# A change to a kernel

A Trainium2 kernel in raw Bass. Each change is traced through the code before it is run; then its result is given, and at the end why.

## The inputs

From the reference program:

~~~python
D_MODEL = 1024
BATCH = 1
SEQ = 128
DEPTH = 1
DEC_BATCH = 1
DEC_SEQ = 512
PAST_LEN = 128
GRID_W = 64
N_DIFF_HEADS = 4
DIFF_HEAD_DIM = 64
ATT_WIDTH = N_DIFF_HEADS * 2 * DIFF_HEAD_DIM
N_FOURIER_GROUPS = 4
FOURIER_GROUP_DIM = 128
FOURIER_WIDTH = N_FOURIER_GROUPS * FOURIER_GROUP_DIM
MIX_WIDTH = ATT_WIDTH + FOURIER_WIDTH
IN_WIDTH = 3 * ATT_WIDTH + FOURIER_WIDTH
ROPE_BASE = 10000.0
Q_BLOCK = 128
N_PEER_HEADS = 8
PEER_KEY_DIM = 256
N_KEYS = 128
N_EXPERTS = N_KEYS * N_KEYS
PEER_TOPK = 16
TOKEN_BLOCK = 128
EPS = 1e-6
kernel_name = "hybrid_diffattn_fnet_peer_dit_step"
_drawn_inputs = setup_inputs
def setup_inputs(seed: int = 0) -> dict:
    key = jax.random.key(seed)
    ks = jax.random.split(key, 24)
    f32 = jnp.float32
    nrm = lambda k, shp, sc: jax.random.normal(k, shp, f32) * sc
    D = D_MODEL
    cshape = (DEC_BATCH, DEPTH, PAST_LEN, N_DIFF_HEADS, 2 * DIFF_HEAD_DIM)
    return {
        "x_prompt": nrm(ks[0], (BATCH, SEQ, D), 1.0),
        "x_sample": nrm(ks[1], (DEC_BATCH, DEC_SEQ, D), 1.0),
        "cache_k": nrm(ks[2], cshape, 1.0),
        "cache_v": nrm(ks[3], cshape, 1.0),
        "c": nrm(ks[4], (DEC_BATCH, D), 1.0),
        "c_ctx": nrm(ks[5], (D,), 1.0),
        "w_mod": nrm(ks[6], (DEPTH, D, 6 * D), D ** -0.5),
        "b_mod": nrm(ks[7], (DEPTH, 6 * D), 0.01),
        "norm1_g": 1.0 + nrm(ks[8], (DEPTH, D), 0.05),
        "w_in": nrm(ks[9], (DEPTH, D, IN_WIDTH), D ** -0.5),
        "lam_q1": nrm(ks[10], (DEPTH, DIFF_HEAD_DIM), 0.1),
        "lam_k1": nrm(ks[11], (DEPTH, DIFF_HEAD_DIM), 0.1),
        "lam_q2": nrm(ks[12], (DEPTH, DIFF_HEAD_DIM), 0.1),
        "lam_k2": nrm(ks[13], (DEPTH, DIFF_HEAD_DIM), 0.1),
        "subln_g": 1.0 + nrm(ks[14], (DEPTH, 2 * DIFF_HEAD_DIM), 0.05),
        "w_fourier": nrm(ks[15], (DEPTH, N_FOURIER_GROUPS, FOURIER_GROUP_DIM, FOURIER_GROUP_DIM), FOURIER_GROUP_DIM ** -0.5),
        "w_out": nrm(ks[16], (DEPTH, MIX_WIDTH, D), MIX_WIDTH ** -0.5),
        "norm2_g": 1.0 + nrm(ks[17], (DEPTH, D), 0.05),
        "w_query": nrm(ks[18], (DEPTH, D, N_PEER_HEADS * PEER_KEY_DIM), D ** -0.5),
        "sub_keys": nrm(ks[19], (DEPTH, N_PEER_HEADS, 2, N_KEYS, PEER_KEY_DIM // 2), (PEER_KEY_DIM // 2) ** -0.5),
        "expert_u": nrm(ks[20], (DEPTH, N_EXPERTS, D), D ** -0.5),
        "expert_v": nrm(ks[21], (DEPTH, N_EXPERTS, D), 0.5),
        "final_g": 1.0 + nrm(ks[22], (D,), 0.05),
    }
def setup_inputs(seed=0):
    import zlib
    import numpy as np
    out = dict(_drawn_inputs(seed))
    spreads = {}
    factors = {'lam_q1': 5.712}
    for name, (base, spread) in spreads.items():
        noise = np.random.default_rng([zlib.crc32(name.encode()), seed]).standard_normal(out[name].shape)
        drawn = base * np.exp(spread * noise) if base else spread * noise
        out[name] = __import__('jax').numpy.asarray(drawn.astype(out[name].dtype))
    for name, factor in factors.items():
        out[name] = (out[name] * factor).astype(out[name].dtype)
    return out
~~~

## The kernel

This version passes the check below. Parts that the changes do not touch are left out, as marked.

~~~python
import math
from contextlib import ExitStack
import numpy as np
import concourse.bass as bass
from concourse import mybir
ds = bass.ds
P = 128
D = 1024
KD = D // P
NBLK = 5
NSMP = 4
H = 4
DH = 64
NC = 512
HC = NC // 2
# ... lines 16 to 20 left out
PH = 8
TOPK = 16
NCAND = 80
NKEY = 128
SLOTS = PH * TOPK
LAM_INIT = 0.8 - 0.6 * math.exp(-0.3 * 0)
EPS = 1e-6
NEG = -3.0e38
WRING = 3
NB1 = NKEY
NDEN = 3
# ... lines 32 to 37 stand in the diff
ORDER = (1, 2, 3, 4, 0)
FIN = (4, 0, 1, 2, 3)
QUAD = 4
QUADS = P // QUAD
HALFQ = QUADS // 2
HT2 = NBLK * P // 2
QJOBS = PH * 4
GROUPS = PH * NBLK // 2
SPAN = 32
SPANQ = SPAN // QUAD
GCUT = (0, 8, PAIRS)
TWICE = PAIRS // 2
# ... lines 50 to 54 left out
def chunk_order():
# ... lines 56 to 59 left out
    return {name: i for i, name in enumerate(order)}
# ... lines 61 to 105 left out
def program(nc, xall, condT, w_mod, b_mod, norm1_g, w_in, lam4, subln_g, w_fourier, w_out, norm2_g,
# ... lines 107 to 112 left out
    with ctx:
        def sb(name, shape, dt=f32):
            return ctx.enter_context(nc.sbuf_tensor(name, shape, dt))
        def sem(name):
            return ctx.enter_context(nc.semaphore(name))
        ident = sb("ident", [P, P])
# ... lines 119 to 129 left out
        idx = sb("idx", [P, 2, SLOTS], u32)
        idxn = sb("idxn", [P, 2, RR], u32)
        gates = sb("gates", [P, 2, SLOTS])
        dots = sb("dots", [P, 2, SLOTS])
        sel = sb("sel", [P, 2, SLOTS])
        gsum = sb("gsum", [P, 2, PH])
        rhs_more = sb("rhs_more", [P, QUAD, NKEY])
        XO, G2O, MO, BO, WO, CO = 0, 5120, 7168, 13312, 18432, 35840
        ARENA = 51200
        with ExitStack() as over:
            def laid(name, shape, dt):
                return over.enter_context(nc.sbuf_tensor(name, shape, dt))
# ... lines 142 to 162 left out
        def cutout(lo, n, rows=slice(0, P)):
            return arena[rows, lo:lo + n] if lo < WO else arena_w[rows, lo - WO:lo - WO + n]
        X = cutout(XO, 5120).rearrange("p (b d) -> p b d", b=NBLK)
        fstage = cutout(XO + 2560, 2048).rearrange("p (r m n) -> p r m n", r=2, m=2)
        Wt = cutout(XO, 1280).rearrange("p (r n) -> p r n", r=2)
        probs = cutout(XO + 1280, 2560).rearrange("p (r m n) -> p r m n", r=2, m=2)
        junk = cutout(BO, D)
        chunk = cutout(WO, WRING * KD * NC).rearrange("p (r k n) -> p r k n", r=WRING, k=KD)
        H1 = X
        H2 = [cutout(BO, D)] + [cutout(WO + (MOD_CH + IN_CH) % WRING * KD * NC + b * D, D) for b in range(NSMP - 1)]
        H2.append(cutout(CO + 14336, D))
        mixT = cutout(WO + WRING * KD * NC, 5120).rearrange("p (k t) -> p k t", k=KD)
        G2 = cutout(G2O, 2048).rearrange("p (c d) -> p c d", c=2)
        M = cutout(MO, 6144).rearrange("p (c w d) -> p c w d", c=2, w=3)
        SC2, SH2, G1 = range(3)
        qT2 = cutout(MO, 4 * NBLK * P).rearrange("p (i j t) -> p i j t", i=2, j=2)
        keys = cutout(MO + 4 * NBLK * P, 2048).rearrange("p (g n) -> p g n", g=16)
        wq_in = [cutout(CO + 10240, KD * NC).rearrange("p (k n) -> p k n", k=KD)] + [chunk[:, r] for r in (0, 2, 1)]
        wq_hi = [wq_hi_even, wq_hi_odd] * 2
        wq_lo = [wq_lo_first[:, :, :]] + [w_lo[:, r] for r in (0, 2, 1)]
        gbuf = cutout(WO, NKEY * P).rearrange("p (c i t) -> p c i t", c=2, t=HB)
        lhs1 = [cutout(lo + w * 512, 512).rearrange("p (t n) -> p t n", t=QUAD)
# ... lines 185 to 191 stand in the diff
        pos = cutout(XO + 2560, 640).bitcast(u32).rearrange("p (b h j) -> p b h j", b=NBLK, h=PH)
        cand = cutout(XO + 3200, 2 * NCAND).rearrange("p (h n) -> p h n", h=2)
        cand2 = cutout(XO + 3360, 2 * NCAND).rearrange("p (h n) -> p h n", h=2)
        rest = cutout(XO + 3520, 512).rearrange("p (i j n) -> p i j n", i=2, j=2)
        idxf = cutout(XO + 3520, 128).bitcast(bf16).rearrange("p (w j h) -> p w j h", h=PH, w=2)
        ranks = cutout(XO + 3648, 128).bitcast(bf16).rearrange("p (w n) -> p w n", w=2)
        far, rowf, colf, lowf = [cutout(XO + lo, 64).bitcast(bf16) for lo in (3776, 3840, 3904, 3968)]
        posb = cutout(XO + 4032, 128).bitcast(u32).rearrange("p (h j) -> p h j", h=PH)
# ... lines 200 to 206 stand in the diff
        n2high = cutout(WO + 16384 + 5 * P, P // 2).bitcast(bf16)
        def by_rank(t):
            return t.rearrange("p h j -> p j h")
        def spread(t):
            return t.rearrange("p (j h) -> p j h", h=PH)
        accS = cutout(XO, 2 * D).rearrange("p (s d) -> p s d", s=2)
        h2row = (H2[4], H2[0])
        V_in = cutout(BO + 1024, 2 * D).rearrange("p (j d) -> p j d", j=2)
        rows_under = sb("rows_under", [P, 6, D])
        late = sb("late", [P, (NBLK + 1) * D])
# ... lines 217 to 223 left out
        V_hi, V_lo = [[t[:, :, lo:lo + P] for lo in (0, P + TD)] for t in (hT_hi, hT_lo)]
        rowr = [rows_under[:, r, :] for r in range(6)] + [cutout(BO + 3072 + r * D, D) for r in range(2)]
# ... lines 226 to 252 left out
        gates_d = nc.dram_tensor("gates_scratch", (PAIRS, P, 2 * NDEN, 2, HB), f32, kind="Internal").ap()
        ps = ctx.enter_context(nc.psum_tensor("ps", [P, 8, NC], f32))
        s_x = sem("s_x"); s_cond = sem("s_cond"); s_const = sem("s_const"); s_bmod = sem("s_bmod")
        s_gbc = sem("s_gbc"); s_kc = sem("s_kc"); s_vc = sem("s_vc"); s_rope = sem("s_rope")
        s_dft = sem("s_dft"); s_wq = [sem(f"s_wq{i}") for i in range(4)]; s_keys = sem("s_keys"); s_fing = sem("s_fing")
        s_chunk = [sem(f"s_chunk{i}") for i in range(WRING)]
        s_chunk_used = sem("s_chunk_used")
        s_xr = [sem(f"s_xr{b}") for b in range(NBLK)]
        s_out = sem("s_out")
        s_set = sem("s_set"); s_exps = sem("s_exps"); s_sil = sem("s_sil")
        s_lamsum = sem("s_lamsum"); s_lamexp = sem("s_lamexp"); s_lam = sem("s_lam")
        s_fill1 = sem("s_fill1"); s_hthi = sem("s_hthi"); s_whi = sem("s_whi"); s_wlo = sem("s_wlo"); s_wused = sem("s_wused"); s_act1 = sem("s_act1"); s_dve1 = sem("s_dve1")
        s_rows = sem("s_rows"); s_bc = sem("s_bc")
        s_sq1 = sem("s_sq1"); s_var1 = sem("s_var1"); s_rstd1 = sem("s_rstd1"); s_h1 = sem("s_h1"); s_mod2 = sem("s_mod2")
        s_dftr = sem("s_dftr"); s_fly = sem("s_fly")
        s_scores = sem("s_scores"); s_amax = sem("s_amax"); s_exp = sem("s_exp"); s_w = sem("s_w")
        s_wT = sem("s_wT"); s_wTc = sem("s_wTc"); s_pv = sem("s_pv"); s_praw = sem("s_praw"); s_asq = sem("s_asq"); s_avar = sem("s_avar")
        s_arstd = sem("s_arstd"); s_att = sem("s_att"); s_attT = sem("s_attT"); s_mix = sem("s_mix")
        s_fill2 = sem("s_fill2"); s_h2hi = sem("s_h2hi"); s_dve2 = sem("s_dve2")
        s_qhi = sem("s_qhi"); s_qlo = sem("s_qlo"); s_qlop = sem("s_qlop"); s_qfill = sem("s_qfill"); s_qev = sem("s_qev"); s_score = sem("s_score"); s_taken = sem("s_taken")
        s_x1 = sem("s_x1"); s_sq2 = sem("s_sq2"); s_var2 = sem("s_var2"); s_rstd2 = sem("s_rstd2"); s_h2 = sem("s_h2")
# ... lines 274 to 280 stand in the diff
        s_vin = [sem(f"s_vin{i}") for i in range(2)]
        s_gin = [sem(f"s_gin{i}") for i in range(2)]
        s_uhi = sem("s_uhi"); s_ulo = sem("s_ulo"); s_vhi = sem("s_vhi"); s_vlo = sem("s_vlo")
        s_a = sem("s_a"); s_ge = sem("s_ge"); s_c = sem("s_c"); s_chi = sem("s_chi"); s_clo = sem("s_clo")
        s_v = sem("s_v")
        s_row = [sem(f"s_row{i}") for i in range(RR)]
        s_used = sem("s_used"); s_gelu = sem("s_gelu"); s_coef = sem("s_coef")
        s_x2 = sem("s_x2"); s_sq3 = sem("s_sq3"); s_var3 = sem("s_var3"); s_rstd3 = sem("s_rstd3"); s_y = sem("s_y")
        s_step = sem("s_step"); s_setp = sem("s_setp")
        CHUNK = chunk_order()
        DFT_C = MOD_CH + IN_CH
# ... lines 292 to 308 left out
        def _(sp):
            for i in range(CHUNKS):
# ... lines 311 to 314 left out
                if i < DFT_C:
                    kind, at = list(CHUNK)[i]
                    c = at if kind == "mod" else [IN_COL[x] for x in ("k", "q", "v", "f")][at]
                    src = (w_mod_v if kind == "mod" else w_in_v)[:, :, c * NC:(c + 1) * NC]
                elif i == DFT_C:
                    src = dft_seq_d[:, :, 0, :]
                else:
                    c = i - OUT_C
                    src = w_out_v[:, :, c * NC:(c + 1) * NC]
                sp.dma_start(dftS if i == DFT_C else chunk[:, i % WRING], src).then_inc(s_chunk[i % WRING], 16)
# ... lines 325 to 357 left out
            sp.wait_ge(s_score, PH * NBLK)
# ... lines 359 to 361 left out
            for b in range(1, NDEN + 1):
                for half in range(2):
                    sp.wait_ge(s_gev, QUADS * (b - 1) + QUADS // 2 * (half + 1))
# ... lines 365 to 398 left out
            at = [GCUT[1] // 2] + [2 * NBLK + 3 * b for b in range(NBLK + 1)] + [TWICE]
            for b in range(NBLK + 1):
# ... lines 401 to 403 left out
                else:
                    sp.dma_start(fing, final_g.unsqueeze(0).broadcast_to([P, D])).then_inc(s_fing, 16)
# ... lines 406 to 411 left out
        def _(pool):
# ... lines 413 to 439 left out
            def stage_rows(k, i, g, count):
                at = (2 * i + g) * RR
                src = idx[:, k, at:at + RR] if isinstance(i, int) else idx[:, k, ds(at, RR)]
                pool.tensor_copy(idxn[:, g, :], src).then_inc(s_ix, 1)
                pool.wait_ge(s_ix, 2 * i + g + count + 1)
                pool.sem_inc(s_staged, 1)
            def fetch(table, i, g, count, row, first):
                if first and row == 0:
                    pool.wait_ge(s_gout[0], 16 * NDEN)
# ... lines 449 to 451 left out
                if first and row == 6:
                    pool.wait_ge(s_gq, QUADS * NDEN)
# ... lines 454 to 467 left out
            def gate_rows(b, p):
                q = (b - 1) * QUADS + p
                if p == AIDED:
                    pool.wait_ge(s_selT, b)
                if q >= RR1:
                    pool.wait_ge(s_gq, q - RR1 + 1)
                for t in range(QUAD):
                    at = p * QUAD + t
                    ins = pool.tensor_scalar(rhs1[AIDED][:, t, :], iota[:, :], selT[:, b % 2, 0, at:at + 1],
                                             selT[:, b % 2, 1, at:at + 1], ALU.is_equal, ALU.mult)
                ins.then_inc(s_rhs1p, 1)
            pool.wait_ge(s_mix, NBLK)
            pool.tensor_scalar(slope, iota[:, :], -2.0, None, ALU.mult).then_inc(s_tab, 1)
            pool.tensor_tensor(n2, iota[:, :], iota[:, :], ALU.mult).then_inc(s_tab, 1)
            pool.wait_ge(s_tab, 2)
            pool.tensor_copy(n2high, n2).then_inc(s_tab, 1)
            pool.wait_ge(s_tab, 3)
            pool.tensor_tensor(n2low, n2, n2high, ALU.subtract).then_inc(s_tab, 1)
            pool.tensor_scalar(n2top, n2high, ident[:, 96:97], None, ALU.mult).then_inc(s_tab, 1)
            pool.wait_ge(s_tab, 5)
            pool.tensor_scalar(n2low, n2low, ident[:, 97:98], None, ALU.mult).then_inc(s_tab, 1)
            pool.wait_ge(s_tab, 6)
            pool.tensor_tensor(n2rows, n2top, n2low, ALU.add).then_inc(s_tab, 1)
            pool.wait_ge(s_tab, 7)
# ... lines 492 to 497 left out
            for ci in (2, 3):
# ... lines 499 to 503 left out
                if ci == 2:
                    pool.tensor_tensor(curve[0:32], token_of(0), by_key(slope[0:32]), ALU.mult).then_inc(s_curve, 1)
                    pool.wait_ge(s_curve, 1)
            for i, lo in enumerate((32, 64)):
                pool.tensor_copy(curve[lo:lo + SPAN], token_of(lo)).then_inc(s_curve, 1)
                pool.wait_ge(s_curve, 2 + i)
            pool.tensor_copy(curve[96:128], by_key(n2rows[96:128])).then_inc(s_curve, 1)
            pool.wait_ge(s_curve, 4)
            pool.wait_ge(s_qfill, 24)
            pool.memset(stack[96:128], 1.0).then_inc(s_curve, 1)
            pool.wait_ge(s_curve, 5)
# ... lines 515 to 517 left out
            pool.wait_ge(s_idx, 1)
# ... lines 519 to 524 left out
            pool.memset(cutout(XO, 2 * D), 0.0).then_inc(s_acc0, 1)
            with pool.Fori(1, SLOTS // 16) as i:
                sixteen(expert_u, 0, i, 0)
            pool.wait_ge(s_idx, 2)
# ... lines 529 to 535 left out
        def _(act):
            act.dma_start(cond[:, :, :], condT).then_inc(s_cond, 16)
            act.dma_start(bmod, b_mod).then_inc(s_bmod, 16)
            act.dma_start(ident[:, :], ident_d).then_inc(s_const, 16)
            act.dma_start(lamv[:, :, :], lam4.unsqueeze(0).broadcast_to([P, 4, DH])).then_inc(s_const, 16)
            act.dma_start(gsub[:, :], subln_g.unsqueeze(1)).then_inc(s_const, 16)
            act.dma_start(gbc[:, 0, :], norm1_g.unsqueeze(0).broadcast_to([P, D])).then_inc(s_gbc, 16)
            act.dma_start(gbc[:, 1, :], norm2_g.unsqueeze(0).broadcast_to([P, D])).then_inc(s_gbc, 16)
# ... lines 544 to 550 left out
            for b in range(NBLK):
                if b:
                    act.wait_ge(s_sq1, b)
                act.activation(junk, X[:, b], ACT.Square, accum_out=ss[:, b:b + 1]).then_inc(s_sq1, 1)
# ... lines 555 to 560 left out
            def mod_out(j):
                src = bank1("mod", j)
                if j >= 2:
                    act.wait_ge(s_bc, 4 * (j - 1))
                act.copy(rows[:, j % 2, :], src[:, 0:HC]).then_inc(s_rows, 1)
# ... lines 566 to 573 left out
            def weights_high(ci):
                i = CHUNK["in", ci]
                act.wait_ge(s_chunk[i % WRING], 16 * (i // WRING + 1))
                for k in range(KD):
# ... lines 578 to 581 left out
                    act.copy(w_hi[ci][:, k, :], chunk[:, i % WRING, k, :]).then_inc(s_whi, 1)
            def rows_high(b):
                for half in range(2):
                    src = bank1("hT", b, half).rearrange("p (k t) -> p k t", k=4)
                    act.copy(HT_hi[:, 4 * half:4 * half + 4, b * P:(b + 1) * P], src).then_inc(s_hthi, 1)
# ... lines 587 to 596 left out
            for ci, c in enumerate(("k", "q")):
                if ci:
                    between(1)
                for b in range(NBLK):
                    if b == 0:
# ... lines 602 to 604 left out
                        act.copy(heads[:, 0, :], bank1("z", c, 0)).then_inc(s_act1, 1)
# ... lines 606 to 608 left out
                    else:
                        dst = kT if c == "k" else qT
                        at = (b - 1) * P if c == "q" or b == 1 else b * P
# ... lines 612 to 620 left out
            for b in range(NBLK):
# ... lines 622 to 624 left out
                act.copy(V[:, vb, :], bank1("z", "v", b)).then_inc(s_act1, 1)
# ... lines 626 to 630 left out
            for b in range(NBLK):
                act.copy(F[:, b, :], bank1("z", "f", b)).then_inc(s_act1, 1)
            act.copy(fold[:, 0], bank1("fold", 0).rearrange("p (g n) -> p g n", g=4)).then_inc(s_act1, 1)
            units = [(s, g) for s in range(2) for g in range(4)]
            def mix_out(u):
                s, g = u
                src = bank1("fmix", s, g)
                if s == 0:
                    act.copy(mixT[:, 4 + g, 0:P], src[:, 0:P]).then_inc(s_act1, 1)
                else:
                    act.copy(mixT[:, 4 + g, P:NBLK * P].rearrange("p (q r) -> p r q", r=4),
                             src.rearrange("p (r q) -> p r q", r=4)).then_inc(s_act1, 1)
            for i, u in enumerate(units):
                src = bank1("fa", *u)
                if u[0]:
                    act.copy(by_rest(i, 0), src.rearrange("p (r m q) -> p r m q", r=2, m=2)).then_inc(s_act1, 1)
                else:
                    act.copy(fstage[:, i % 2, 0, 0:P], src[:, 0:P]).then_inc(s_act1, 1)
# ... lines 649 to 664 left out
            def weights_out(i):
# ... lines 666 to 669 left out
                if b == 0:
                    act.copy(WtT[:, i % 2, 0, :], ps[:, 4, 0:P]).then_inc(s_wTc, 1)
                else:
                    act.copy(WtT[:, i % 2, 0:4, :], ps[:, 4, :].rearrange("p (s n) -> p s n", s=4))
                    act.copy(WtT[:, i % 2, 4, :], ps[:, 5, 0:P]).then_inc(s_wTc, 1)
            def values_out(b):
# ... lines 676 to 678 left out
                act.copy(att[b % 2], ps[:, 6, :]).then_inc(s_praw, 1)
# ... lines 680 to 707 left out
            def square2(b):
                act.wait_ge(s_x1, 2 * (b + 1))
                act.activation(H2[b], X[:, b], ACT.Square, accum_out=ss[:, b:b + 1]).then_inc(s_sq2, 1)
            def query_high(ci, ks):
                act.wait_ge(s_wq[ci], 16)
                for k in ks:
                    act.copy(wq_hi[ci][:, k, :], wq_in[ci][:, k, :]).then_inc(s_qhi, 1)
            def turned_high(b):
                for half in range(2):
                    i = B2.pos["h2T", b, half]
                    act.wait_ge(s_fill2, i + 1)
                    act.copy(hT_hi[:, 4 * half:4 * half + 4, b * P:(b + 1) * P],
                             ps[:, i % 8, :].rearrange("p (k t) -> p k t", k=4)).then_inc(s_h2hi, 1)
# ... lines 721 to 732 left out
            for m in range(QJOBS):
                h, z_, w = m // 4, m // 2 % 2, m % 2
                act.wait_ge(s_qfill, m + 1)
                if h >= 2:
                    act.wait_ge(s_score, NBLK * (h - 1))
                act.copy(qT2[:, h % 2, w, z_ * HT2:(z_ + 1) * HT2], ps[:, 4 + m % 4, 0:HT2]).then_inc(s_qev, 1)
                if m % 8 < 4 and m < 24:
                    query_high(m // 8 + 1, range(m % 8 * 2, m % 8 * 2 + 2))
            def one_hot(q):
                act.wait_ge(s_diff, q + 1)
                if q >= LR:
# ... lines 744 to 749 stand in the diff
            def sel_out(b):
                act.wait_ge(s_selfill, b)
                act.copy(selT[:, b % 2], ps[:, 0, 0:2 * P].rearrange("p (w t) -> p w t", w=2)).then_inc(s_selT, 1)
            def share_exps(n):
                act.wait_ge(s_top, n + 1)
                act.activation(top[:, n], top[:, n], ACT.Exp).then_inc(s_gexp, 1)
            def split_u(n, r, k):
                act.wait_ge(s_uin[r], 16 * k)
                act.copy(U_hi[:, r], U_in[:, r]).then_inc(s_uhi, 1)
            def split_v(n, r, k, first):
                act.wait_ge(s_vin[r], 16 * k)
                if not first:
# ... lines 762 to 767 stand in the diff
                one_hot(q)
            for q in range(NDEN * QUADS):
                b, p = q // QUADS + 1, q % QUADS
                if b >= 2 and p in (0, HALFQ):
                    act.wait_ge(s_gout[p // HALFQ], 16 * (b - 1))
                act.wait_ge(s_gq, q + 1)
                at = p % HALFQ * QUAD
                act.copy(gbuf[:, p // HALFQ, :, at:at + QUAD],
                         ps[:, 2 + q % 4, :].rearrange("p (t n) -> p n t", t=QUAD)).then_inc(s_gev, 1)
                if q + LR - 1 < NDEN * QUADS:
# ... lines 778 to 784 stand in the diff
                if b == NDEN and p == 12:
                    share_exps(b)
                if b == NDEN and p in (10, 14):
                    split_u(p // 14, p // 14, 1)
                if b == NDEN and p == 18:
                    split_v(0, 0, 1, True)
            share_exps(NDEN + 1)
            def experts(i, first, last):
                for j in range(2):
                    n = i * 2 + j
                    act.wait_ge(s_a, n + 1)
                    if not first:
                        act.wait_ge(s_clo, n - 1)
                    act.activation(act_t[:, j], ps[:, j, 0:TD], ACT.Gelu).then_inc(s_ge, 1)
# ... lines 799 to 801 left out
                    act.copy(C_hi[:, j], act_t[:, j]).then_inc(s_chi, 1)
                    if not (last and j):
                        split_v(n + 1, 1 - j, i + 1 + j, first and j == 0)
# ... lines 805 to 807 left out
            act.wait_ge(s_gout[0], 16 * NDEN)
            act.wait_ge(s_gout[1], 16 * (NDEN - 1))
# ... lines 810 to 827 left out
            for n, b in enumerate(FIN):
                act.wait_ge(s_x2, n + 1)
                dst = accS[:, SPARSE.index(b)] if b in SPARSE else tmp2[b - 1]
                act.activation(dst, XF[:, b], ACT.Square, accum_out=ss[:, b:b + 1]).then_inc(s_sq3, 1)
        @block.vector
        def _(dve):
            steps = [0]
            def link(ins):
                steps[0] += 1
                ins.then_inc(s_step, 1)
                dve.wait_ge(s_step, steps[0])
            def note1(ins):
                steps[0] += 1
                ins.then_inc(s_step, 1)
# ... lines 842 to 849 left out
            dve.tensor_tensor(sil[:, :, :, 0], cond[:, :, :], sig, ALU.mult).then_inc(s_sil, 1)
            dve.wait_ge(s_const, 48)
            link(dve.tensor_tensor(lamv[:, 0:2, :], lamv[:, 0:2, :], lamv[:, 2:4, :], ALU.mult))
            dve.tensor_reduce(lam[:, 0:2], lamv[:, 0:2, :], AX.X, ALU.add).then_inc(s_lamsum, 1)
# ... lines 854 to 856 left out
            dve.tensor_scalar(lam[:, 7:8], gsub[:, :], 1.0 - LAM_INIT, None, ALU.mult).then_inc(s_lam, 1)
            dve.wait_ge(s_sq1, NBLK)
            dve.tensor_scalar(ss[:, :], ss[:, :], 1.0 / D, EPS, ALU.mult, ALU.add).then_inc(s_var1, 1)
# ... lines 860 to 865 left out
            def normalised(b):
# ... lines 867 to 869 left out
                dve.tensor_tensor(H1[:, b], H1[:, b], M1[:, c, 1, :], ALU.add).then_inc(s_h1, 1)
# ... lines 871 to 874 left out
            def rope(c, b):
# ... lines 876 to 890 left out
                for w in range(2):
                    sw = sin[:, :, w, :].unsqueeze(1).broadcast_to([P, 8, 2, 16])
                    ins = dve.tensor_tensor(t1[:, :, :, w, :], zu[:, :, :, 1 - w, :], sw, ALU.mult)
                steps[0] += 1
                ins.then_inc(s_step, 1)
                dve.wait_ge(s_step, steps[0])
                dve.tensor_tensor(out, ropet[:, 0, :], ropet[:, 1, :], ALU.add).then_inc(s_dve1, 1)
# ... lines 898 to 903 left out
            def rows_low(b):
                for half in range(2):
                    dve.wait_ge(s_hthi, 2 * b + half + 1)
                    at = (slice(None), slice(4 * half, 4 * half + 4), slice(b * P, (b + 1) * P))
                    dve.tensor_tensor(HT_lo[at], ps[:, B1.pos[("hT", b, half)] % 8, :].rearrange("p (k t) -> p k t", k=4),
                                      HT_hi[at].bitcast(f32), ALU.subtract).then_inc(s_dve1, 1)
# ... lines 910 to 945 left out
            half = note1(dve.tensor_tensor(F[:, 3], F[:, 1], F[:, 3], ALU.subtract))
            blocks_in(4)
            dve.tensor_tensor(pairs13, F[:, 2], F[:, 4], ALU.add)
            half = note1(dve.tensor_tensor(F[:, 4], F[:, 2], F[:, 4], ALU.subtract))
            dve.wait_ge(s_step, half)
# ... lines 951 to 954 left out
            for i, u in enumerate(units):
                src = bank1("fb", *u)
                if i >= 2:
                    dve.wait_ge(s_fill1, B1.pos[("fmix",) + units[i - 2]] + 1)
                if u[0]:
                    dve.tensor_copy(by_rest(i, 1), src.rearrange("p (r m q) -> p r m q", r=2, m=2)).then_inc(s_dve1, 1)
                else:
                    dve.tensor_copy(fstage[:, i % 2, 1, 0:P], src[:, 0:P]).then_inc(s_dve1, 1)
# ... lines 963 to 976 left out
            def combine(i):
# ... lines 978 to 982 left out
                dve.scalar_tensor_tensor(out=Wt[:, i % 2, 0:n_], in0=probs[:, i % 2, 1, 0:n_], scalar=asum[:, i % 2, 1:2],
                                         in1=Wt[:, i % 2, 0:n_], op0=ALU.mult, op1=ALU.add).then_inc(s_w, 1)
            def att_var(b):
                dve.wait_ge(s_asq, H * (b + 1))
                dve.tensor_scalar(ss4[:, 0, :], ss4[:, 0, :], 1.0 / P, EPS, ALU.mult, ALU.add).then_inc(s_avar, 1)
            def att_norm(b):
                dve.wait_ge(s_arstd, b + 1)
                a = att[b % 2].rearrange("p (h e) -> p h e", h=H)
                dve.tensor_tensor(a, a, ss4[:, 1, :].unsqueeze(2).broadcast_to([P, H, P]), ALU.mult).then_inc(s_att, 1)
# ... lines 992 to 1007 left out
            def make_h2(b):
                c = min(b, 1)
                dve.wait_ge(s_sq2, b + 1)
                dve.tensor_scalar(ss[:, b:b + 1], ss[:, b:b + 1], 1.0 / D, EPS, ALU.mult, ALU.add).then_inc(s_var2, 1)
# ... lines 1012 to 1014 left out
                dve.tensor_tensor(H2[b], H2[b], M[:, c, SH2, :], ALU.add).then_inc(s_h2, 1)
            def merge(b, half):
# ... lines 1017 to 1020 left out
                src = bank2("merge", b, half)
                dve.tensor_tensor(H2[b][:, cols], src, M[:, c, G1, cols], ALU.mult).then_inc(s_dve2, 1)
                dve.wait_ge(s_dve2, B2.emptied(B2.pos[("merge", b, half)])[1])
                dve.tensor_tensor(X[:, b, cols], X[:, b, cols], H2[b][:, cols], ALU.add).then_inc(s_x1, 1)
            def turned_low(b):
                for half in range(2):
                    dve.wait_ge(s_h2hi, 2 * b + half + 1)
                    at = (slice(None), slice(4 * half, 4 * half + 4), slice(b * P, (b + 1) * P))
                    dve.tensor_tensor(hT_lo[at], bank2("h2T", b, half).rearrange("p (k t) -> p k t", k=4),
                                      hT_hi[at].bitcast(f32), ALU.subtract).then_inc(s_dve2, 1)
# ... lines 1031 to 1058 left out
            def note(ins):
                steps[0] += 1
                ins.then_inc(s_step, 1)
                return steps[0]
            quads = [0]
            def gate_quads(b, count):
                for _ in range(count if b else 0):
                    gate_rows(b, quads[0] % QUADS)
                    quads[0] += 2 if quads[0] % RR1 == AIDED - 1 else 1
# ... lines 1068 to 1076 left out
            def pair_first(n, g):
                for hh in range(2):
                    dve.wait_ge(s_step, made[hh])
                    made[hh] = note(dve.max(top[:, n, 2 * g + hh, 0:8], cand[:, hh, :]))
            def pair_rest(n, g):
                for hh in range(2):
                    dve.wait_ge(s_step, made[hh])
# ... lines 1084 to 1086 left out
            def pair_second(n, g):
                for hh in range(2):
                    dve.wait_ge(s_step, made[hh])
                    made[hh] = note(dve.max(top[:, n, 2 * g + hh, 8:16], cand2[:, hh, :]))
            def pair_last(n, g):
                for hh in range(2):
                    dve.wait_ge(s_step, made[hh])
                    made[hh] = note(dve.max_index(pos[:, n, 2 * g + hh, 8:16], top[:, n, 2 * g + hh, 8:16], cand2[:, hh, :]))
            def key_tops(i, paired):
                chains = [(c, w) for c in (2 * i, 2 * i + 1) for w in range(2)]
                def at(c, w):
# ... lines 1098 to 1108 left out
                for k, (c, w) in enumerate(chains):
                    values, _, others, bank = at(c, w)
                    dve.wait_ge(s_step, done[k])
# ... lines 1112 to 1119 left out
                for k, (c, w) in enumerate(chains):
                    values, _, others, _ = at(c, w)
                    dve.wait_ge(s_step, done[k])
                    done[k] = note(dve.max(values[:, 8:16], others))
                if paired:
                    pair_rest(*paired)
                for k, (c, w) in enumerate(chains):
                    values, places_, others, _ = at(c, w)
                    dve.wait_ge(s_step, done[k])
                    done[k] = note(dve.max_index(places_[:, 8:16], values[:, 8:16], others))
# ... lines 1130 to 1132 left out
            def select(n, bd=0, share=(0, 0, 0, 0)):
                b = ORDER[n]
                link(dve.tensor_copy(gsum[:, 1, :], top[:, n, :, 0]))
                dve.tensor_tensor(top[:, n], top[:, n],
                                  gsum[:, 1, :].unsqueeze(2).broadcast_to([P, PH, TOPK]),
                                  ALU.subtract).then_inc(s_top, 1)
                link(dve.tensor_copy(idxf, besti[:, n].rearrange("p h w j -> p w j h")))
                dve.tensor_scalar(posb[:, :, :], pos[:, n], 3, None, ALU.logical_shift_right)
                link(dve.tensor_scalar(pos[:, n], pos[:, n], 7, None, ALU.bitwise_and))
                link(dve.scalar_tensor_tensor(out=spread(far), in0=by_rank(posb[:, :, :]), scalar=9.0, in1=by_rank(pos[:, n]),
                                              op0=ALU.is_equal, op1=ALU.mult))
                dve.tensor_scalar(spread(rowf), by_rank(posb[:, :, :]), -1.0, 0.0, ALU.add, ALU.max)
                dve.tensor_scalar(spread(colf), by_rank(posb[:, :, :]), 1.0, 8.0, ALU.is_equal, ALU.mult)
# ... lines 1146 to 1179 stand in the diff
                    dve.wait_ge(s_selT, b)
                q = (b - 1) * QUADS + p
                if q >= RR1:
                    dve.wait_ge(s_gq, q - RR1 + 1)
                for t in range(QUAD):
                    at = p * QUAD + t
                    ins = dve.tensor_scalar(rhs1[q % RR1][:, t, :], iota[:, :], selT[:, b % 2, 0, at:at + 1],
                                            selT[:, b % 2, 1, at:at + 1], ALU.is_equal, ALU.mult)
                ins.then_inc(s_rhs1, 1)
            def choose(n, bd, pairs_share, select_share, weights_share):
                pair_sums(n, 3)
                gate_quads(bd, pairs_share)
                pair_first(n, 3)
                gate_quads(bd, pairs_share)
                pair_rest(n, 3)
                pair_second(n, 3)
                pair_last(n, 3)
                dve.wait_ge(s_step, made[1])
# ... lines 1198 to 1205 stand in the diff
                dve.wait_ge(s_vhi, n + 1)
                dve.tensor_tensor(V_lo[r], V_in[:, r].rearrange("p (k n) -> p k n", k=KD), V_hi[r].bitcast(f32),
                                  ALU.subtract).then_inc(s_vlo, 1)
            dve.wait_ge(s_out, 32)
            dve.wait_ge(s_spill, 16 * NBLK)
            dve.tensor_copy(identb, ident[:, :])
            query_low(1, range(KD))
            for i in range(GROUPS):
                key_tops(i, (i % NBLK, i // NBLK - 1) if i >= NBLK else None)
            choose(0, 0, 0, 0, (0, 0))
            choose(1, 1, 2, 3, (2, 6))
# ... lines 1217 to 1221 left out
            gate_quads(3, 6)
            choose(4, 0, 0, 0, (0, 0))
            def experts(turn, g, last, row):
# ... lines 1225 to 1227 left out
                for j in range(2):
# ... lines 1229 to 1231 left out
                    dve.tensor_tensor(sums, sums, weights[:, j], ALU.mult).then_inc(s_c, 1)
# ... lines 1233 to 1242 left out
            def dot_row(k):
                def go(i, q):
                    dve.wait_ge(s_row[q], 16 * (i + 1))
                    at = (i - 16 * k) * 8 + q
                    dst = dots[:, k, at:at + 1] if isinstance(at, int) else dots[:, k, ds(at, 1)]
                    dve.scalar_tensor_tensor(out=rowr[q], in0=rowr[q], scalar=1.0, in1=h2row[k],
                                             op0=ALU.mult, op1=ALU.mult, accum_out=dst).then_inc(s_used, 1)
                return go
            def add_row(k):
                def go(i, q):
                    dve.wait_ge(s_row[q], 16 * (i + 1))
                    dve.wait_ge(s_used, i * 8 + q)
                    at = (i - 32 - 16 * k) * 8 + q
                    c = dots[:, k, at:at + 1] if isinstance(at, int) else dots[:, k, ds(at, 1)]
                    dve.scalar_tensor_tensor(out=accS[:, k], in0=rowr[q], scalar=c, in1=accS[:, k],
                                             op0=ALU.mult, op1=ALU.add).then_inc(s_used, 1)
                return go
            def coefs(k):
                dve.wait_ge(s_gelu, k + 1)
                dve.tensor_tensor(dots[:, k, :], dots[:, k, :], gates[:, 1 - k, :], ALU.mult).then_inc(s_coef, 1)
                dve.wait_ge(s_coef, k + 1)
            def residual(n):
# ... lines 1265 to 1277 left out
                dve.tensor_tensor(XF[:, b], XF[:, b], a, ALU.add).then_inc(s_x2, 1)
            def norm3(n):
# ... lines 1280 to 1283 left out
                dve.tensor_scalar(ss[:, b:b + 1], ss[:, b:b + 1], 1.0 / D, EPS, ALU.mult, ALU.add).then_inc(s_var3, 1)
                dve.wait_ge(s_rstd3, n + 1)
                dve.scalar_tensor_tensor(out=XF[:, b], in0=XF[:, b], scalar=rstd[:, b:b + 1], in1=fing,
                                         op0=ALU.mult, op1=ALU.mult).then_inc(s_y, 1)
# ... lines 1288 to 1310 left out
        def _(pe):
# ... lines 1312 to 1322 left out
            def modulation(j):
# ... lines 1324 to 1334 left out
                for q in range(4):
                    at = q // 2 * HC
# ... lines 1337 to 1547 left out
            def query(m):
# ... lines 1549 to 1555 left out
                for k in range(KD):
# ... lines 1557 to 1560 left out
                    last = products3(ps[:, 4 + m % 4, 0:HT2], wq_hi[ci][:, k, cols], wq_lo[ci][:, k, cols],
# ... lines 1562 to 1567 left out
                    elif k == KD - 1:
                        last.then_inc(s_qfill, 1)
            for m in range(QJOBS):
                query(m)
                if m == 1:
                    turned(4)
            for n in range(NBLK):
                score((PH - 1) * NBLK + n)
            def stack_fill(b):
                pe.wait_ge(s_key2, b)
                if b > 1:
                    pe.wait_ge(s_stack, b - 1)
                for g in range(4):
                    for c in range(3):
# ... lines 1582 to 1594 stand in the diff
                    pe.wait_ge(s_stack, b)
                if q >= 2:
                    pe.wait_ge(s_lhs1, q - 1)
                nc.tensor.matmul(ps[:, 6 + q % 2, :], stack[:, b % 2, p // SPANQ, :],
                                 curve[:, p % SPANQ].rearrange("p t n -> p (t n)"), start=True, stop=True).then_inc(s_diff, 1)
            def dense_gates(q):
                pe.wait_ge(s_lhs1, q + 1)
                if q % RR1 == AIDED:
                    pe.wait_ge(s_rhs1p, q // RR1 + 1)
                else:
                    pe.wait_ge(s_rhs1, q // RR1 * AIDED + q % RR1 + 1)
                if q >= 4:
                    pe.wait_ge(s_gev, q - 3)
                for t in range(QUAD):
                    last = nc.tensor.matmul(ps[:, 2 + q % 4, t * P:(t + 1) * P], lhs1[q % LR][:, t, :],
                                            rhs1[q % RR1][:, t, :], start=True, stop=True)
                last.then_inc(s_gq, 1)
# ... lines 1612 to 1617 stand in the diff
                differences(q)
            for q in range(NDEN * QUADS):
# ... lines 1620 to 1626 stand in the diff
            def scores_u(n, j, first):
                pe.wait_ge(s_ulo, n + 1)
                if not first:
                    pe.wait_ge(s_ge, n - 1)
                for k in range(KD):
                    last = products3(ps[:, j, 0:TD], U_hi[:, j, k, :], U_lo[:, j, k, :],
                                     hT_hi[:, k, P:P + TD], hT_lo[:, k, P:P + TD], k == 0, k == KD - 1)
                last.then_inc(s_a, 1)
            def sums_v(n, j, start, stop):
                pe.wait_ge(s_clo, n + 1)
                pe.wait_ge(s_vlo, n + 1)
                for b in range(NDEN):
                    tok = slice(b * P, (b + 1) * P)
                    for half in range(2):
                        col = slice(half * 4, (half + 1) * 4)
                        last = products3(ps[:, 2 + 2 * b + half, :], C_hi[:, j, tok], C_lo[:, j, tok],
                                         V_hi[j][:, col, :], V_lo[j][:, col, :], start, stop)
                last.then_inc(s_v, 1)
            def experts(i, first, last):
# ... lines 1646 to 1651 left out
            pe.wait_ge(s_gev, QUADS * NDEN)
# ... lines 1653 to 1659 left out
def _constants():
    ident = np.eye(P, dtype=np.float32)
# ... lines 1662 to 1678 left out
def kernel(**inputs):
# ... lines 1680 to 1682 left out
    ident, cos, sin, seq, ch = _constants()
# ... lines 1684 to 1707 left out
~~~

## The check

Each version is built for the chip and then run in the instruction-level simulator with its race detector on. The run must end, and the outputs must be finite and agree with the reference within bounds. A version can fail by a data race, a semaphore race, a deadlock, NaN or inf, wrong values, a read of memory that it has not written, or a refusal by the build. The simulator fills memory that was never written with NaN and refuses most reads of bytes that still belong to an earlier tile.

## Change 1, to the kernel above

~~~diff
--- before.py
+++ after.py
@@ -32,6 +32,7 @@
 TD = NDEN * P
 PAIRS = NB1 // 2
 SPARSE = (4, 0)
+LATE_PICK = 4
 RPB = 4
 RR = 8
 SEG = NB1 // 4
@@ -185,7 +186,7 @@
                 for lo in (WO + 16384, CO + 12288) for w in range(2)]
         rhs1 = [cutout(CO + 13312 + w * 512, 512).rearrange("p (t n) -> p t n", t=QUAD) for w in range(2)] + [rhs_more[:, :, :],
                 cutout(BO + 3072, 512).rearrange("p (t n) -> p t n", t=QUAD)]
-        onehot = cutout(BO + 4096, 1024).bitcast(bf16).rearrange("p (j s) -> p j s", j=TOPK)
+        onehots = [cutout(lo, 1024).bitcast(bf16).rearrange("p (j s) -> p j s", j=TOPK) for lo in (BO + 4096, MO + 3072)]
         besti = cutout(XO, 1280).bitcast(u32).rearrange("p (b h w j) -> p b h w j", b=NBLK, h=PH, w=2)
         best = cutout(XO + 1280, 640).rearrange("p (r b h w j) -> p r b h w j", r=2, b=NBLK, h=2, w=2)
         top = cutout(XO + 1920, 640).rearrange("p (b h j) -> p b h j", b=NBLK, h=PH)
@@ -200,7 +201,7 @@
         selT = cutout(XO + 4160, 512).rearrange("p (i j t) -> p i j t", i=2, j=2)
         key2 = cutout(XO + 4672, 192).bitcast(bf16).rearrange("p (c n) -> p c n", c=3)
         identb = cutout(XO + 4864, 64).bitcast(bf16)
-        square = cutout(BO + 4096, P)
+        square = cutout(XO + 4928, P)
         stack = cutout(BO + 3584, 512).bitcast(bf16).rearrange("p (b g n) -> p b g n", b=2, g=4)
         curve = cutout(CO + 10240, 2048).bitcast(bf16).rearrange("p (q t n) -> p q t n", q=SPANQ, t=QUAD)
         slope, n2, n2low, n2rows, n2top = [cutout(WO + 16384 + i * P, P) for i in range(5)]
@@ -274,7 +275,7 @@
         s_top = sem("s_top"); s_gexp = sem("s_gexp"); s_idx = sem("s_idx"); s_gate = sem("s_gate")
         s_staged = sem("s_staged"); s_ix = sem("s_ix")
         s_spill = sem("s_spill"); s_xf = sem("s_xf")
-        s_selT = sem("s_selT"); s_selfill = sem("s_selfill"); s_diff = sem("s_diff"); s_key2 = sem("s_key2"); s_stackfill = sem("s_stackfill"); s_stack = sem("s_stack"); s_curve = sem("s_curve"); s_tab = sem("s_tab"); s_lhs1 = sem("s_lhs1"); s_rhs1 = sem("s_rhs1"); s_rhs1p = sem("s_rhs1p")
+        s_selT = sem("s_selT"); s_selfill = sem("s_selfill"); s_diff = sem("s_diff"); s_key2 = sem("s_key2"); s_eqs = sem("s_eqs"); s_picked = sem("s_picked"); s_keysq = sem("s_keysq"); s_keysq0 = sem("s_keysq0"); s_stackfill = sem("s_stackfill"); s_stack = sem("s_stack"); s_curve = sem("s_curve"); s_tab = sem("s_tab"); s_lhs1 = sem("s_lhs1"); s_rhs1 = sem("s_rhs1"); s_rhs1p = sem("s_rhs1p")
         s_gq = sem("s_gq"); s_gev = sem("s_gev"); s_gout = [sem(f"s_gout{i}") for i in range(2)]
         s_gpart = [sem(f"s_gpart{i}") for i in range(len(GCUT) - 1)]; s_acc0 = sem("s_acc0")
         s_uin = [sem(f"s_uin{i}") for i in range(2)]
@@ -744,6 +745,15 @@
                     act.wait_ge(s_gq, q - LR + 1)
                 act.activation(lhs1[q % LR], ps[:, 6 + q % 2, :].rearrange("p (t n) -> p t n", t=QUAD),
                                ACT.Relu, bias=1.0, scale=-1.0).then_inc(s_lhs1, 1)
+            def key_squares(n):
+                act.wait_ge(s_picked, 2 * n + 2)
+                if n:
+                    act.wait_ge(s_stackfill, n)
+                    act.wait_ge(s_key2, n)
+                act.copy(key2[:, 0, :], ps[:, 0, 256:384]).then_inc(s_keysq0, 1)
+                act.activation(square, ps[:, 0, 256:384], ACT.Square).then_inc(s_keysq0, 1)
+                act.wait_ge(s_keysq0, 2 * n + 2)
+                act.copy(key2[:, 1, :], square).then_inc(s_keysq, 1)
             def stack_out(b):
                 act.wait_ge(s_stackfill, b)
                 act.copy(stack[0:96, b % 2], ps[0:96, 1, :].rearrange("p (g n) -> p g n", g=4)).then_inc(s_stack, 1)
@@ -762,6 +772,7 @@
                     act.wait_ge(s_v, n - 1)
                 act.copy(V_hi[r], V_in[:, r].rearrange("p (k n) -> p k n", k=KD)).then_inc(s_vhi, 1)
             share_exps(0)
+            key_squares(0)
             stack_out(1)
             sel_out(1)
             for q in range(LR - 1):
@@ -778,7 +789,9 @@
                     one_hot(q + LR - 1)
                 if b < NDEN and p == 12:
                     share_exps(b)
-                if b < NDEN and p == 25:
+                if b < NDEN and p == 23:
+                    key_squares(b)
+                if b < NDEN and p == 27:
                     stack_out(b + 1)
                 if b < NDEN and p == 28:
                     sel_out(b + 1)
@@ -1146,34 +1159,48 @@
                 link(dve.tensor_tensor(spread(lowf), by_rank(pos[:, n]), spread(far), ALU.subtract))
                 dve.tensor_tensor(ranks[:, 0, :], rowf, far, ALU.add)
                 link(dve.tensor_tensor(ranks[:, 1, :], colf, lowf, ALU.add))
-                if n:
-                    dve.wait_ge(s_selfill, min(n, NDEN))
                 for w in range(2):
                     gate_quads(bd, share[2 * w])
+                    onehot = onehots[w if n < LATE_PICK else 0]
                     o4 = onehot.rearrange("p j (s h) -> p j s h", h=PH)
+                    if n and n < LATE_PICK:
+                        dve.wait_ge(s_picked, 2 * n - 1 + w)
+                    elif n >= LATE_PICK and w == 0:
+                        dve.wait_ge(s_picked, 2 * LATE_PICK)
                     link(dve.tensor_tensor(o4, spread(ranks[:, w, :]).unsqueeze(1).broadcast_to([P, TOPK, TOPK, PH]),
                                            places[:, :, :].unsqueeze(2).broadcast_to([P, TOPK, TOPK, PH]), ALU.is_equal))
-                    eqs = note(dve.tensor_tensor(o4, o4, idxf[:, w].unsqueeze(2).broadcast_to([P, TOPK, TOPK, PH]), ALU.mult))
-                    gate_quads(bd, share[2 * w + 1])
-                    dve.wait_ge(s_step, eqs)
+                    eqs = dve.tensor_tensor(o4, o4, idxf[:, w].unsqueeze(2).broadcast_to([P, TOPK, TOPK, PH]), ALU.mult)
+                    if n < LATE_PICK:
+                        eqs.then_inc(s_eqs, 1)
+                        gate_quads(bd, share[2 * w + 1])
+                        continue
+                    link(eqs)
                     for n_ in (8, 4, 2):
                         link(dve.tensor_tensor(onehot[:, 0:n_], onehot[:, 0:n_], onehot[:, n_:2 * n_], ALU.add))
                     link(dve.tensor_tensor(sel[:, w, :].rearrange("p (h s) -> p s h", h=PH), spread(onehot[:, 0]),
                                            spread(onehot[:, 1]), ALU.add))
+                if ORDER[n] in SPARSE and n >= LATE_PICK:
+                    choice_rows(n, sel[:, 0, :], sel[:, 1, :])
+            def choice_rows(n, first, second):
+                dve.scalar_tensor_tensor(out=idx[:, SPARSE.index(ORDER[n]), :], in0=first, scalar=float(NKEY), in1=second,
+                                         op0=ALU.mult, op1=ALU.add).then_inc(s_idx, 1)
+            def finish(n):
                 if n < NDEN:
-                    dve.tensor_copy(key2[:, 0, :], sel[:, 1, :])
-                    link(dve.tensor_tensor(square, sel[:, 1, :], sel[:, 1, :], ALU.mult))
-                    link(dve.tensor_copy(key2[:, 1, :], square))
+                    dve.wait_ge(s_keysq, n + 1)
                     dve.tensor_tensor(key2[:, 2, :], square, key2[:, 1, :], ALU.subtract).then_inc(s_key2, 1)
-                if b in SPARSE:
-                    dve.scalar_tensor_tensor(out=idx[:, SPARSE.index(b), :], in0=sel[:, 0, :], scalar=float(NKEY), in1=sel[:, 1, :],
-                                             op0=ALU.mult, op1=ALU.add).then_inc(s_idx, 1)
+                elif n < LATE_PICK:
+                    dve.wait_ge(s_picked, 2 * n + 2)
+                    dve.tensor_copy(sel[:, 1, :].rearrange("p (h j) -> p h j", h=PH), spread(ps[:, 0, 256:384]).rearrange("p j h -> p h j"))
+                    dve.wait_ge(s_step, note(dve.tensor_copy(sel[:, 0, :].rearrange("p (h j) -> p h j", h=PH),
+                                                             spread(ps[:, 0, 384:512]).rearrange("p j h -> p h j"))))
+                    choice_rows(n, sel[:, 0, :], sel[:, 1, :])
             def gate_weights(n):
                 b = ORDER[n]
                 dve.wait_ge(s_gexp, n + 1)
                 link(dve.tensor_reduce(gsum[:, 0, :], top[:, n], AX.X, ALU.add))
                 link(dve.reciprocal(gsum[:, 0, :], gsum[:, 0, :]))
-                dve.tensor_tensor(gates[:, min(b, 1), :].rearrange("p (h j) -> p h j", h=PH), top[:, n],
+                dve.tensor_tensor((spread(gates[:, 1, :]).rearrange("p j h -> p h j") if n < NDEN else
+                                   gates[:, min(b, 1), :].rearrange("p (h j) -> p h j", h=PH)), top[:, n],
                                   gsum[:, 0, :].unsqueeze(2).broadcast_to([P, PH, TOPK]), ALU.mult).then_inc(s_gate, 1)
             def gate_rows(b, p):
                 if p == 0:
@@ -1198,8 +1225,11 @@
                 select(n, bd, (select_share,) * 4)
                 gate_quads(bd, weights_share[0])
                 gate_weights(n)
+                finish(n)
                 gate_quads(bd, weights_share[1])
             def split_u(n, r):
+                if isinstance(n, int) and n == 1:
+                    dve.wait_ge(s_picked, 2 * LATE_PICK)
                 dve.wait_ge(s_uhi, n + 1)
                 dve.tensor_tensor(U_lo[:, r], U_in[:, r], U_hi[:, r].bitcast(f32), ALU.subtract).then_inc(s_ulo, 1)
             def split_v(n, r):
@@ -1582,13 +1612,25 @@
                         last = nc.tensor.matmul(ps[SPAN * c:SPAN * c + SPAN, 1, g * P:(g + 1) * P],
                                                 identb[:, SPAN * g:SPAN * g + SPAN], key2[:, c, :], start=True, stop=True)
                 last.then_inc(s_stackfill, 1)
+            def pick(n, w):
+                pe.wait_ge(s_eqs, 2 * n + w + 1)
+                if n and w == 0:
+                    pe.wait_ge(s_selT, n)
+                if n and w == 1:
+                    pe.wait_ge(s_keysq, n)
+                for j in range(TOPK):
+                    if w == 0 and n < NDEN:
+                        last = nc.tensor.matmul(ps[:, 0, 0:P], onehots[0][:, j, :], identb, start=(j == 0), stop=(j == TOPK - 1))
+                    else:
+                        at = 256 if w else 384
+                        last = nc.tensor.matmul(ps[:, 0, at:at + P], identb, onehots[w][:, j, :],
+                                                start=(j == 0), stop=(j == TOPK - 1))
+                last.then_inc(s_picked, 1)
             def selT_fill(b):
                 pe.wait_ge(s_gate, b)
                 if b > 1:
                     pe.wait_ge(s_selT, b - 1)
-                for w, src in enumerate((sel[:, 0, :], gates[:, 1, :])):
-                    last = nc.tensor.transpose(ps[:, 0, w * P:(w + 1) * P], src, ident[:, :])
-                last.then_inc(s_selfill, 1)
+                nc.tensor.transpose(ps[:, 0, P:2 * P], gates[:, 1, :], ident[:, :]).then_inc(s_selfill, 1)
             def differences(q):
                 b, p = q // QUADS + 1, q % QUADS
                 if p == 0:
@@ -1612,6 +1654,8 @@
             pe.wait_ge(s_qev, QJOBS)
             pe.wait_ge(s_taken, PH * NBLK)
             pe.wait_ge(s_curve, 5)
+            pick(0, 0)
+            pick(0, 1)
             stack_fill(1)
             selT_fill(1)
             for q in range(LR - 1):
@@ -1620,7 +1664,9 @@
                 dense_gates(q)
                 if q + LR - 1 < NDEN * QUADS:
                     differences(q + LR - 1)
-                if q % QUADS == 24 and q // QUADS + 1 < NDEN:
+                if q % QUADS in (16, 21):
+                    pick(q // QUADS + 1, (q % QUADS - 16) // 5)
+                if q % QUADS == 26 and q // QUADS + 1 < NDEN:
                     stack_fill(q // QUADS + 2)
                 if q % QUADS == 27 and q // QUADS + 1 < NDEN:
                     selT_fill(q // QUADS + 2)
~~~

### Trace

1. Hunks in order.
- `LATE_PICK = 4` is added.
- `onehot` becomes `onehots` at BO+4096 and MO+3072, 1024 words each.
- `square` moves to XO+4928, 128 words.
- `s_eqs`, `s_picked`, `s_keysq` and `s_keysq0` are added.
- ACT gains `key_squares`, which reads bank 0 and writes `key2` and `square`. It is called at the start and at p == 23; `stack_out` moves from p == 25 to p == 27.
- DVE `select` loses the `s_selfill` wait. For n < 4 it leaves the 16-way sum to PE. `choice_rows` and `finish` are new, and `gates` takes slot-major order for n < 3.
- DVE `split_u` gains a wait for n == 1.
- PE gains `pick` into bank 0 columns 0:128, 256:384 and 384:512. `selT_fill` keeps one transpose. Picks sit after q%32 = 16 and 21, and `stack_fill` moves from 24 to 26.

2. Addresses. In the XO area `posb` ends at 4160, `selT` at 4672, `key2` at 4864 and `identb` at 4928. `square` takes 4928 to 5056, inside 5120, and overlaps no printed view of that phase. X itself is spilled first (`dve.wait_ge(s_spill, 16 * NBLK)`), and ACT writes `square` only after picks that depend on DVE work past that wait. `places` is placed in left-out lines.

3. `onehots[1]` covers MO+3072 to MO+4096. `qT2` ends at MO+2560 and `keys` spans MO+2560 to MO+4608, so it lies on `keys`. Can PE still read `keys`? DVE reaches `select` only after all `key_tops`, which consume every score, so those reads are over. Where U_in, U_hi and U_lo lie is left out. The new wait in `split_u`, `s_picked` ≥ 8 before U_lo for n == 1, would cover U_lo[1] lying there. U_in and U_hi in that place cannot be excluded from print.

4. Meaning of the picks. For w=0 and n<3 the stationary operand is `onehots[0][:, j, :]` and the moving one is `identb`. The result is the transpose: slots on partitions, tokens on columns, summed over 16 j. For w=1 `identb` is stationary, giving tokens by slots. Slot order is (s h). `gates` is written through `spread(gates[:, 1, :])`, also (j h), so after the transpose the index row, the gate row and `key2` share one slot order. The sum over slots is indifferent to it. Values are integers to 127, exact in bf16, and PSUM adds fp32. Both operands are bf16, M and N are 128, one bank: legal.

5. Bits in bank 0. `start` on `pick(n,1)` clears the bank's bits, but the PSUM page says the data stays, and `pick(n,0)` has closed its group. The transpose writes only columns 128:256. No group is open across another's start, so `sel_out` reads good data at 0:256.

6. Removed wait `s_selfill`. It kept DVE from overwriting `gates[:,1]` and `sel` while PE transposed them. `sel` is no longer a PE source. For gates in n=1: `choose(1, 1, 2, 3, (2, 6))` runs `gate_rows(1, 0)` first, which waits `s_selT` ≥ 1, and ACT issues that after `s_selfill` ≥ 1. The write in `gate_weights(1)` is therefore behind the transpose. n=2 and n=3 have the same shape if bd equals n; those calls are left out. n=4 writes `gates[:,0]`.

7. Reuse of the one-hots. `s_picked` after pick(n,w) is 2n+w+1. At n=1, w=0 DVE waits 1 (pick(0,0)) and at w=1 it waits 2. At n=3 the values are 5 and 6, being pick(2,0) and pick(2,1). At n=4 it waits 8, the last pick. `s_eqs` is 2n+w+1 likewise, so pick(3,1) waits 8 and gets 8. PE visits q=16, 21, 48, 53, 80, 85, so picks 1 to 3 all occur.

8. Could `idxf` or `ranks` be overwritten by the next block's `select` before the un-noted equality products finish? `finish(n)` waits `s_keysq` n+1, behind `s_picked` 2n+2, behind `s_eqs` 2n+2. For n=3 it waits `s_picked` 8. Both products are complete.

9. Bank 0 between engines. `key_squares(0)` reads after `s_picked` 2. The next PE write there is `selT_fill(1)`, behind `stack_fill(1)` with `s_key2` 1, behind `s_keysq` 1. `pick(1,0)` waits `s_selT` 1, so `sel_out(1)` has read; `pick(1,1)` also waits `s_keysq` 1. `finish(3)` on DVE reads bank 0 after both picks; ACT's last reader, `sel_out(3)`, precedes `pick(3,0)`. The next PE writer, `scores_u`, follows all 96 dense quads in PE's queue; the final quads need DVE's `gate_quads(3, 6)`, after `choose(3)`. No collision.

10. `key2` and `square`. ACT waits `s_stackfill` n and `s_key2` n before overwriting, and `s_keysq0` 2n+2 before reading `square`. Counts are 2, 4, 6, matched by two increments each. DVE reads both after `s_keysq` and writes row 2; PE reads after `s_key2`. Each new semaphore has one incrementing engine.

11. Deadlock, block 1. DVE makes three quads of every four. Before equality w=0 it has made 2+2+3 = 7, up to q=8; before w=1, 13, up to q=16. `dense_gates(16)` needs that 13th, so pick(1,0) finds its data, and pick(1,1) at 21 needs the 17th quad, made in `weights_share[0]`. At `finish(1)` DVE has made 18, up to q=22, and q=23 is Pool's. So `s_gq` 24 is reachable. ACT at q=23 also needs `s_diff` 27, and `differences(26)` stands right after `dense_gates(23)`. It then runs `key_squares(1)` with `s_picked` already 4, and DVE is released to make quad 24. The margin is exact but sufficient.

12. Next, PE `stack_fill(2)` at q=26 has `s_key2` 2. ACT's `stack_out(2)` at p=27 follows `one_hot(30)`, whose difference is issued after dense 27. `selT_fill(2)` at q=27 has `s_gate` 2, and `sel_out(2)` at 28 follows. `differences(32)` at q=29 has `s_stack` 2. No cycle.

13. Block 3. `finish(3)` needs pick(3,1) after dense 85, the 17th DVE quad. The six quads made afterwards leave 18 before, which suits shares 2, 3, (2, 0); the actual call is left out. At the start, ACT's `share_exps(0)` and `key_squares(0)` meet in the order DVE supplies them, and picks need only `s_curve` and `s_taken` besides.

14. n=3 values: columns 256:384 go to `sel[:,1]` and 384:512 to `sel[:,0]`, both turned back to (h j), the order of `gates` for n=3. `idx[:,0]` is formed after the second copy's step. DVE takes one PSUM input per copy. `s_idx` rises first for block 4, then for block 0, as Pool expects.

15. Weighing. No fault is found in the printed lines. The riskiest new access is DVE's write of `onehots[1]` over MO+3072. For U_lo[1] it is closed by `dve.wait_ge(s_picked, 2 * LATE_PICK)`, but the placement of the expert buffers is unseen. The tightest order is `finish(1)`, closed by Pool's quad 23. The forecast is that the check is passed.

Verdict before the run: it passes the check (chance of passing: 82 in 100).

### Result

The version passed the check. It also gave the right result on a Trainium2 chip.

## Why change 1 passed

A near version deadlocked:

~~~text
DeadlockException: Deadlock detected!
simulate(): machine quiescent with 75 timeline(s) still parked — deadlock:
  core 0 I-1072: parked on SemWait { wait: SyncWait { sync_type: semaphore, id: 184, ant_name: Some("s_selT"), wait_mode: sem_ge_imm, wait_value: Some(1), wait_reg: None }, receive_overhead_ns: 35 }
  core 0 I-123: parked on SemWait { wait: SyncWait { sync_type: semaphore, id: 200, ant_name: Some("s_gev"), wait_mode: sem_ge_imm, wait_value: Some(16), wait_reg: None }, receive_overhead_ns: 0 }
[cut]
~~~

From that version to this one:

~~~diff
--- before.py
+++ after.py
@@ -1166,5 +1166,5 @@
                     if n and n < LATE_PICK:
                         dve.wait_ge(s_picked, 2 * n - 1 + w)
-                    elif w == 0:
+                    elif n >= LATE_PICK and w == 0:
                         dve.wait_ge(s_picked, 2 * LATE_PICK)
                     link(dve.tensor_tensor(o4, spread(ranks[:, w, :]).unsqueeze(1).broadcast_to([P, TOPK, TOPK, PH]),
~~~

The place that could most easily have broken is the first call, `choose(0, 0, 0, 0, (0, 0))`. No earlier pick exists there, so `select` must not wait on `s_picked` before its first equality product.

The passing code has `if n and n < LATE_PICK` and then `elif n >= LATE_PICK and w == 0`, so n = 0 meets neither wait. In the near version n = 0, w = 0 failed the first test and fell into `elif w == 0`, which waits for `2 * LATE_PICK` = 8. That value comes only after pick(3, 1). Even `pick(0, 0)` waits `s_eqs` ≥ 1, which the vector engine increments after that wait. The ring closes on itself.

The message shows two victims downstream: a wait for `s_selT` ≥ 1, likely Pool's first `gate_rows`, and a wait for `s_gev` ≥ 16, the first half-block of `QUADS // 2` = 16, likely on the sync queue. The vector engine's own entry is cut, so its place in the ring is read from the code. The deciding rule comes from the code: a wait must be reachable by increments that do not depend on it.

For later n the waits are 2n − 1 + w, so 1 and 2 at n = 1 and 5 and 6 at n = 3. At n = 4 it is 8, and all eight picks have their products by then.

The trace in hindsight. The forecast was right. Steps 7 and 11 decided it: each `s_picked` wait from n = 1 on is met by an earlier pick, and 18 vector quads before `finish(1)`, with Pool's q = 23, reach `s_gq` 24. Recounted, one line is false, without effect on the verdict: step 13 says that the first picks need only `s_curve` and `s_taken` besides, but `pe.wait_ge(s_qev, QJOBS)` stands before them too, and ACT makes those increments before `share_exps(0)`. Step 7 is incomplete: it starts at n = 1 and never says that n = 0 takes no wait, the branch on which the near version hung; step 13's line on the start does not test it either. Steps 2 and 3 left `places` and the expert buffers open, and steps 6 and 13 rested on the left-out calls of `choose`. The pass settles those in the simulator, and the right result on the chip agrees for that run.

To carry over. When a loop body gains a wait for the release of a reused buffer, run every branch at the first trip: an `elif` meant for the last trips may also catch n = 0 and wait for increments that the same engine has yet to enable.
